# A change to a kernel

A Trainium2 kernel in raw Bass. Each change is traced through the code before it is run; then its result is given, and at the end why.

## The inputs

From the reference program:

~~~python
D_MODEL = 1024
BATCH = 1
SEQ = 2048
DEPTH = 1
DEC_BATCH = 1
DEC_SEQ = 64
PAST_LEN = 512
CHUNK = 64
Q_BLOCK = 128
MIX_WIDTH = D_MODEL
GLA_WIDTH = MIX_WIDTH // 2
GLA_HEADS = 4
GLA_DV = GLA_WIDTH // GLA_HEADS
GLA_DK = GLA_DV // 2
GLA_KEY = GLA_HEADS * GLA_DK
GATE_RANK = 16
GATE_NORM = 16.0
SB_WIDTH = MIX_WIDTH - GLA_WIDTH
SB_HEADS = 8
SB_HD = SB_WIDTH // SB_HEADS
D_FF = 4 * D_MODEL
EPS = 1e-6
SPLITS = (GLA_KEY, GLA_KEY, GLA_WIDTH, GLA_WIDTH, GATE_RANK, SB_WIDTH, SB_WIDTH, SB_WIDTH)
IN_COLS = sum(SPLITS)
SPLIT_IDX = [int(i) for i in np.cumsum(SPLITS)[:-1]]
kernel_name = 'gla_stickbreaking_hybrid_stream_step'
_drawn_inputs = setup_inputs
def setup_inputs(seed: int = 0) -> dict:
    key = jax.random.key(seed)
    ks = jax.random.split(key, 20)
    f32 = jnp.float32
    nrm = lambda k, s, sc: jax.random.normal(k, s, f32) * sc
    return {
        'x_prompt': nrm(ks[0], (BATCH, SEQ, D_MODEL), 1.0),
        'x_sample': nrm(ks[1], (DEC_BATCH, DEC_SEQ, D_MODEL), 1.0),
        'cache_sb_k': nrm(ks[2], (DEPTH, DEC_BATCH, PAST_LEN, SB_HEADS, SB_HD), 1.0),
        'cache_sb_v': nrm(ks[3], (DEPTH, DEC_BATCH, PAST_LEN, SB_HEADS, SB_HD), 1.0),
        'state_gla': nrm(ks[4], (DEPTH, DEC_BATCH, GLA_HEADS, GLA_DK, GLA_DV), 0.5),
        'norm1_g': 1.0 + nrm(ks[5], (DEPTH, D_MODEL), 0.02),
        'w_in': nrm(ks[6], (DEPTH, D_MODEL, IN_COLS), D_MODEL ** -0.5),
        'w_a2': nrm(ks[7], (DEPTH, GATE_RANK, GLA_KEY), GATE_RANK ** -0.5),
        'b_a2': nrm(ks[8], (DEPTH, GLA_KEY), 0.1),
        'q_norm_g': 1.0 + nrm(ks[9], (DEPTH, SB_HD), 0.02),
        'k_norm_g': 1.0 + nrm(ks[10], (DEPTH, SB_HD), 0.02),
        'gla_norm_g': 1.0 + nrm(ks[11], (DEPTH, GLA_DV), 0.02),
        'w_out': nrm(ks[12], (DEPTH, MIX_WIDTH, D_MODEL), MIX_WIDTH ** -0.5),
        'norm2_g': 1.0 + nrm(ks[13], (DEPTH, D_MODEL), 0.02),
        'w_up': nrm(ks[14], (DEPTH, D_MODEL, D_FF), D_MODEL ** -0.5),
        'w_down': nrm(ks[15], (DEPTH, D_FF, D_MODEL), D_FF ** -0.5),
    }
def setup_inputs(seed=0):
    import zlib
    import numpy as np
    out = dict(_drawn_inputs(seed))
    spreads = {}
    factors = {'q_norm_g': 52.858, 'gla_norm_g': 6.638, 'norm2_g': 3.265}
    for name, (base, spread) in spreads.items():
        noise = np.random.default_rng([zlib.crc32(name.encode()), seed]).standard_normal(out[name].shape)
        drawn = base * np.exp(spread * noise) if base else spread * noise
        out[name] = __import__('jax').numpy.asarray(drawn.astype(out[name].dtype))
    for name, factor in factors.items():
        out[name] = (out[name] * factor).astype(out[name].dtype)
    return out
~~~

## The kernel

This version passes the check below. Parts that the changes do not touch are left out, as marked.

~~~python
from collections import namedtuple
from contextlib import ExitStack
import concourse.bass as bass
from concourse import mybir
F32 = mybir.dt.float32
F32R = mybir.dt.float32r
ALU = mybir.AluOpType
ACT = mybir.ActivationFunctionType
AX = mybir.AxisListType
P = 128
D = 1024
KC = D // P
# ... lines 13 to 17 left out
GLA_HEADS, DK, DV = 4, 64, 128
SB_HEADS, HD = 8, 64
# ... lines 20 to 22 left out
EPS = 1e-6
NEG = -(2.0 ** 100)
CHUNK = 64
LEVELS = (32, 16, 8, 4, 2, 1)
# ... lines 27 to 29 left out
FULL_BLOCKS = 3
BT = 4
LAST_BT = TILES - FULL_BLOCKS * BT
class Pool:
# ... lines 34 to 38 left out
        done = self.ctx.__exit__(*a)
# ... lines 40 to 43 left out
    def sb(self, name, shape, dt=F32):
        return self.ctx.enter_context(self.nc.sbuf_tensor(f"{self.tag}_{name}", shape, dt))
    def ps(self, name, shape, dt=F32):
        return self.ctx.enter_context(self.nc.psum_tensor(f"{self.tag}_{name}", shape, dt))
    def sem(self, name):
        self.semaphores.append(self.nc.alloc_semaphore(f"{self.tag}_{name}"))
# ... lines 50 to 54 left out
def raw(ap):
    return ap.bitcast(F32)
# ... lines 57 to 67 left out
def phase_project(nc, x, cache_k, norm_g, w_in, w_a2, b_a2, qg, kg, ident, qT, kT, new_k, new_v, gqk, gv, sgate, la):
    with Pool(nc, "pj") as m:
        idt = m.sb("idt", [P, P])
        gb = m.sb("gb", [P, D])
        g64 = m.sb("g64", [P, 2, HD])
        wa2 = m.sb("wa2", [32, 256])
        half_pow = m.sb("half_pow", [P, SB_HEADS])
# ... lines 75 to 77 left out
        xh = m.sb("xh", [P, KC, LAST_BT * P], F32R)
        xl = m.sb("xl", [P, KC, LAST_BT * P], F32R)
# ... lines 80 to 106 left out
        s_x, s_sq, s_r1, s_rx, s_xn = m.sems("x", 2), m.sem("sq"), m.sem("r1"), m.sem("rx"), m.sem("xn")
# ... lines 108 to 122 left out
        Q_, K_, V_, GATE_, LAST_ = 0, 1, 2, 3, 5
        TX_USES = 3 * BT + 2
        BANKS, RING = 4, 2
# ... lines 126 to 277 left out
            def high_halves(b, j):
                act.wait_ge(s_pj, b * NG * BT + min(j + 1, BT))
                for a in range(2):
                    act.wait_ge(s_tx, b * TX_USES + 2 * j + a + 1)
                    act.activation(xh[:, 4 * a:4 * a + 4, j * P:(j + 1) * P],
                                   tx[:, a].rearrange("p (c k) -> p c k", k=P), ACT.Copy).then_inc(s_xh, 1)
# ... lines 284 to 543 left out
NL = len(LEVELS)
# ... lines 545 to 548 left out
def phase_gla(nc, gqk, gv, sgate, la, gla_g, state_in, ident, sum_mats, end_mat, score_mask, mix, new_state):
    with Pool(nc, "gl") as m:
        idt = m.sb("idt", [P, P])
# ... lines 552 to 555 left out
        gb = m.sb("gb", [P, GLA_HEADS, DV])
        half_pow = m.sb("half_pow", [P, GLA_HEADS])
# ... lines 558 to 723 left out
        def _(act):
# ... lines 725 to 728 left out
            def slot(h, p, stages, sample):
# ... lines 730 to 734 left out
                if 1 in stages:
# ... lines 736 to 739 left out
                    act.activation(qkT[:, p, 0:2], pt[:, 0:2 * P].rearrange("p (c k) -> p c k", k=P), ACT.Copy,
                                   scale=DK ** -0.5).then_inc(s_trq, 1)
# ... lines 742 to 749 left out
        def _(dve):
# ... lines 751 to 754 left out
            def new_states(h, p, t, c, sample):
                dve.wait_ge(s_ua, 2 * t + c + 1)
                for a in range(2):
                    src = st[:, p, c, a]
                    dst = st[:, p, 1, a] if c == 0 else st[:, 1 - p, 0, a]
                    end = NL * P + CHUNK * c + CHUNK - 1
# ... lines 761 to 767 left out
            def level_sums(t, pair):
                for i in range(NL):
                    for e in range(2):
# ... lines 771 to 776 left out
                        part = sm[:, hd, i * CHUNK:(i + 1) * CHUNK].rearrange("p (n l) -> p n l", l=LEVELS[i])
# ... lines 778 to 822 left out
        def _(pool):
# ... lines 824 to 826 left out
            def slot(h, p, stages, sample):
# ... lines 828 to 842 left out
                if 3 in stages:
                    pool.wait_ge(s_on, t2 + 1)
                    pool.wait_ge(s_md[p2], 16 * h2)
                    pool.tensor_tensor(mo[:, p2], on[:], sgg[:, p2], ALU.mult).then_inc(s_mo, 1)
                if 2 in stages:
# ... lines 848 to 851 left out
                    pool.tensor_tensor(sgg[:, p1], sg[:, p1], gb[:].rearrange("p h d -> p (h d)"), ALU.mult).then_inc(s_sgg, 1)
            pipeline(pool, slot)
NB = FULL_BLOCKS + 1
NTS = [BT] * FULL_BLOCKS + [LAST_BT]
TOKENS = [BT * P] * FULL_BLOCKS + [BT * P + DEC]
W = LAST_BT * P
FG = 256
# ... lines 859 to 865 stand in the diff
Job = namedtuple("Job", "block heads keys sample")
Unit = namedtuple("Unit", "job e h tile n lo first last")
def attention_jobs():
    jobs = []
    for b in range(NB):
        jobs += [Job(b, (h,), BT * (b + 1), False) for h in range(SB_HEADS)]
    jobs += [Job(NB - 1, (h, h + 1), PAST // P + 1, True) for h in range(0, SB_HEADS, 2)]
    return jobs
def attention_units(jobs):
    units = []
    for k, job in enumerate(jobs):
        for e, h in enumerate(job.heads):
            for i in range(1 if job.sample else BT):
                n = job.keys if job.sample else BT * job.block + i + 1
                hi = n
                while hi > 0:
                    lo = (hi - 1) // UT * UT
                    units.append(Unit(k, e, h, BT if job.sample else i, hi - lo, lo, hi == n, lo == 0))
                    hi = lo
    return units
def dense_order():
    for j in range(BT):
        yield "mix", 0, 0, j
    for b in range(NB):
        nt = NTS[b]
# ... lines 891 to 901 stand in the diff
            for j in range(nt):
                yield "down", b, g, j
                if b + 1 < NB and g == NFG - 2 and j < 2:
                    yield "mix", b + 1, 0, j
# ... lines 906 to 919 stand in the diff
        self.use, self.start, self.end = {}, [], []
        self.u_end, self.d_end = [], []
        at = 0.0
        def bank(key, cost):
            self.use[key] = len(self.end)
            self.start.append(at)
            self.end.append(at + cost)
            return at + cost
        for kind, b, g, j in dense_order():
            if kind in ("mix", "hid"):
                for a in range(2):
                    at = bank((kind, b, j, a), 4 * T_TR)
            elif kind == "out":
# ... lines 933 to 950 stand in the diff
        self.region = [(-100e3, 0.0)] + [(last[b], first[b + 1]) for b in range(NB - 1)]
    def full(self, *key):
        return self.use[key] + 1
    def done(self, *key):
        return self.end[self.use[key]]
    def begun(self, *key):
        return self.start[self.use[key]]
class Streams:
    def __init__(self, *streams):
        self.streams = [[next(s), s] for s in streams]
    def to(self, pos):
        while self.streams:
            s = min(self.streams, key=lambda x: x[0])
            if s[0] > pos:
                break
            at = next(s[1], None)
            if at is None:
                self.streams.remove(s)
            else:
                s[0] = at
def weave(plan, ranges, streams, parts):
    for b in range(NB):
        lo, hi = plan.region[b]
        first, n = ranges[b]
        slots = n + 5
        for i in range(slots):
            s = i - 1
            def unit(k):
                return first + s - k if 0 <= s - k < n else None
            for k, part in enumerate(parts):
                part(unit)
                streams.to(lo + (hi - lo) * (i + (k + 1) / len(parts)) / slots - 1.0)
    streams.to(plan.total + 1e9)
def phase_stream(nc, qT, kT, new_v, cache_v, ident, diag_mask, mix, x, w_out, norm_g, w_up, w_down, y):
    plan = Plan()
# ... lines 986 to 1000 left out
    with Pool(nc, "st") as m:
        idt = m.sb("idt", [P, P])
# ... lines 1003 to 1005 left out
        gb = m.sb("gb", [P, D])
        half_pow = m.sb("half_pow", [P, 1])
        kt = m.sb("kt", [P, 2, NK * P], F32R)
        qh = m.sb("qh", [P, 2, BT * P], F32R)
        ql = m.sb("ql", [P, 2, BT * P], F32R)
# ... lines 1011 to 1017 stand in the diff
        mg = m.sb("mg", [P, 2, 512])
# ... lines 1019 to 1026 stand in the diff
        dr = m.sb("dr", [P, FC, D])
        dh = m.sb("dh", [P, FC, D], F32R)
        dl = m.sb("dl", [P, FC, D], F32R)
        th = m.sb("th", [P, 2, FC, W], F32R)
        tl = m.sb("tl", [P, 2, FC, W], F32R)
        z = m.ps("z", [P, 2, 512])
        tp = m.ps("tp", [P, 512])
        po = m.ps("po", [P, 512])
        dp = m.ps("dp", [P, BANKS, 512])
        names = ("c", "cr", "cs", "z", "ab", "ex", "ln", "sp", "ss", "gt", "sc", "w", "tr", "wt", "pv", "of")
        s_c, s_cr, s_cs, s_z, s_ab, s_ex, s_ln, s_sp, s_ss, s_gt, s_sc, s_w, s_tr, s_wt, s_pv, s_of = [m.sem(n) for n in names]
        s_kq, s_v = m.sems("kq", 2), m.sems("v", 2)
        names = ("full", "fd", "hi", "ur", "uh", "ul", "dr", "dh", "dl", "rl", "th", "sr", "sq", "msq", "rs", "hn")
        (s_full, s_fd, s_hi, s_ur, s_uh, s_ul, s_dr, s_dh, s_dl, s_rl, s_th, s_sr, s_sq, s_msq, s_rs, s_hn) = [m.sem(n) for n in names]
# ... lines 1041 to 1050 stand in the diff
        def _(sp):
            sp.dma_start(idt[:], ident).then_inc(s_c, 16)
            sp.dma_start(dm[:], diag_mask).then_inc(s_c, 16)
            sp.dma_start(gb[:], bcast_rows(norm_g, D)).then_inc(s_c, 16)
            def load_kq(k):
                job, p = jobs[k], k % 2
# ... lines 1057 to 1059 left out
                for e, h in enumerate(job.heads):
                    key0, q0 = (SEQ, SEQ) if job.sample else (0, job.block * BT * P)
                    sp.dma_start(raw(kt[:, p, e * job.keys * P:(e + 1) * job.keys * P]), kT[h][:, key0:key0 + job.keys * P]).then_inc(s_kq[p], 16)
# ... lines 1063 to 1066 left out
            def load_v(k):
# ... lines 1068 to 1070 left out
                for e, h in enumerate(job.heads):
                    cols = slice(h * HD, (h + 1) * HD)
                    if job.sample:
                        at = e * job.keys
                        sp.dma_start(v[:, p, at:at + PAST // P], cache_v[:, cols].rearrange("(t p) c -> p t c", p=P)).then_inc(s_v[p], 16)
                        sp.dma_start(v[0:DEC, p, at + PAST // P], new_v[SEQ:SEQ + DEC, cols]).then_inc(s_v[p], 16)
                    else:
                        sp.dma_start(v[:, p, 0:job.keys], new_v[0:job.keys * P, cols].rearrange("(t p) c -> p t c", p=P)).then_inc(s_v[p], 16)
            def up_loads():
                for b in range(NB):
                    for k in range(UGENS):
                        i = b * UGENS + k
# ... lines 1083 to 1090 stand in the diff
                        i = b * DGENS + k
                        yield -80e3 if i == 0 else gen_start(plan.d_end, i - 1)
                        if i:
                            sp.wait_ge(s_dl, 2 * i)
                        if k <= OG // 2:
                            src = w_out[:, 2 * k * FG:(2 * k + 1) * FG] if k < OG // 2 else w_up[:, 0:FG]
                            sp.dma_start(dr8, src.rearrange("(c p) n -> p c n", p=P)).then_inc(s_dr, 16)
                        else:
                            f = k - OG // 2 - 1
                            sp.dma_start(dr[:], w_down[f * FG:(f + 1) * FG, :].rearrange("(c p) n -> p c n", p=P)).then_inc(s_dr, 16)
            def mix_loads():
                for b in range(NB):
                    for j in range(NTS[b]):
# ... lines 1104 to 1107 left out
                        else:
                            pb, pj = (b, j - 2) if j >= 2 else (b - 1, NTS[b - 1] + j - 2)
# ... lines 1110 to 1148 left out
        def _(pe):
# ... lines 1150 to 1152 left out
            def logits(u):
# ... lines 1154 to 1165 left out
                mm = pe.matmul(dst, ql[:, p, q0:q0 + P], keys, start=False, stop=not un.first)
                if un.first:
                    mm = pe.matmul(z[:, u % 2, (un.n - 1) * P:un.n * P], idr[:], dmr[:], start=False, stop=True)
                mm.then_inc(s_z, 1)
            def transposes(u):
                pe.wait_ge(s_w, u + 1)
# ... lines 1172 to 1178 stand in the diff
                p = un.job % 2
                tt = tiles_done[u]
                if u == job_first[un.job]:
                    pe.wait_ge(s_v[p], v_need[un.job])
                if un.first and tt >= 1:
                    pe.wait_ge(s_of, tt)
                pe.wait_ge(s_wt, u + 1)
                for c in range(un.n):
                    mm = pe.matmul(po[:, tt % 2 * HD:(tt % 2 + 1) * HD], wt[:, u % 3, c * P:(c + 1) * P],
                                   v[:, p, un.e * jobs[un.job].keys + un.lo + c],
                                   start=(un.first and c == 0), stop=(un.last and c == un.n - 1))
                mm.then_inc(s_pv, 1)
            def free(k):
                if k >= BANKS:
                    pe.wait_ge(s_fd, k - BANKS + 1)
            def mix_tile(b, j):
                t = rows_before[b] + j
                for a2 in range(2):
# ... lines 1197 to 1203 left out
                    src = mg[:, t % 2] if a2 == 0 else ms[:, j]
                    for c in range(4):
                        mm = pe.transpose(dp[:, k % BANKS, c * P:(c + 1) * P], src[:, c * P:(c + 1) * P], idt[:])
                    mm.then_inc(s_full, 1)
            def out_tile(b, gg, j):
# ... lines 1209 to 1217 left out
                hi, lo = (uh, ul) if gg % 2 else (dh8, dl8)
                n = 0
                for q, (xx, ww) in enumerate(((xh, hi), (xh, lo), (xl, hi))):
                    for c in range(KC):
                        if n:
                            yield plan.start[k] + n * T_256
                        mm = pe.matmul(dp[:, k % BANKS, 0:FG], xx[:, c, j * P:(j + 1) * P], ww[:, c, :],
                                       start=(q == 0 and c == 0), stop=(q == 2 and c == KC - 1))
                        n += 1
                mm.then_inc(s_full, 1)
            def hid_tile(b, j):
                for a2 in range(2):
                    k = plan.use["hid", b, j, a2]
                    yield plan.start[k]
                    free(k)
                    if a2 == 0:
# ... lines 1234 to 1250 stand in the diff
                    n = 0
                    for q, (ww, xx) in enumerate(((hi, xh), (hi, xl), (lo, xh))):
                        for c in range(KC):
                            yield plan.start[ks[0]] + n * cost
                            n += 1
                            for k, (at, size) in zip(ks, cuts):
                                if q == 0 and c == 0:
                                    free(k)
                                mm = pe.matmul(dp[:, k % BANKS, 0:size], ww[:, c, f * P:(f + 1) * P], xx[:, c, at:at + size],
                                               start=(q == 0 and c == 0), stop=(q == 2 and c == KC - 1))
                                if q == 2 and c == KC - 1:
                                    mm.then_inc(s_full, 1)
            def down_tile(b, gg, j):
                p = gg % 2
                for n in range(2):
                    k = plan.use["down", b, gg, j, n]
# ... lines 1267 to 1276 stand in the diff
                            at += 1
                            mm = pe.matmul(dp[:, k % BANKS, :], tt[:, p, f, j * P:(j + 1) * P], ww[:, f, n * 512:(n + 1) * 512],
                                           start=(q == 0 and f == 0), stop=(q == 2 and f == FC - 1))
                    mm.then_inc(s_full, 1)
            def dense():
                for kind, b, gg, j in dense_order():
                    if kind == "mix":
                        yield from mix_tile(b, j)
                    elif kind == "out":
# ... lines 1286 to 1291 stand in the diff
                        yield from down_tile(b, gg, j)
            def part0(u):
# ... lines 1294 to 1304 stand in the diff
            act.preload_act_table_set("natural_log_exp_and_others")
            act.wait_ge(s_c, 48)
            act.activation(idr[:], idt[:], ACT.Copy).then_inc(s_cr, 1)
            act.activation(dmr[:], dm[:], ACT.Copy).then_inc(s_cr, 1)
            def absolute(u):
# ... lines 1310 to 1314 left out
            def softplus(u):
                n = units[u].n * P
                act.wait_ge(s_ab, u + 1)
                act.activation(a[:, u % 2, 0:n], a[:, u % 2, 0:n], ACT.Exp, scale=-1.0).then_inc(s_ex, 1)
                act.wait_ge(s_ex, u + 1)
                act.activation(a[:, u % 2, 0:n], a[:, u % 2, 0:n], ACT.Ln, bias=1.0).then_inc(s_ln, 1)
# ... lines 1321 to 1329 stand in the diff
                    act.wait_ge(s_ur, 16 * (i + 1))
                    if i:
                        act.wait_ge(s_full, plan.u_end[i - 1])
                        act.wait_ge(s_ul, 2 * i)
                    for k in range(2):
                        c = slice(4 * k, 4 * k + 4)
                        act.activation(uh[:, c], ur[:, c], ACT.Copy).then_inc(s_uh, 1)
            def down_splits():
                for i in range(NB * DGENS):
                    yield gen_start(plan.d_end, i)
                    act.wait_ge(s_dr, 16 * (i + 1))
                    if i:
                        act.wait_ge(s_full, plan.d_end[i - 1])
                        act.wait_ge(s_dl, 2 * i)
                    for k in range(2):
                        act.activation(dh[:, k], dr[:, k], ACT.Copy).then_inc(s_dh, 1)
            def high_halves():
                for kind, b, _, j in dense_order():
                    if kind in ("mix", "hid"):
                        for a2 in range(2):
                            k = plan.use[kind, b, j, a2]
                            yield plan.end[k]
                            act.wait_ge(s_full, k + 1)
                            act.activation(xh[:, 4 * a2:4 * a2 + 4, j * P:(j + 1) * P],
                                           dp[:, k % BANKS].rearrange("p (c k) -> p c k", k=P), ACT.Copy).then_inc(s_hi, 1)
# ... lines 1355 to 1383 stand in the diff
            def part1(u):
                if u(1) is not None:
                    weights(u(1))
# ... lines 1387 to 1393 stand in the diff
            dve.memset(raw(tl[:, :, :, TOKENS[-1]:W]), 0.0).then_inc(s_cs, 1)
            dve.wait_ge(s_c, 48)
            def negated_softplus(u):
                un = units[u]
                n = un.n * P
                dve.wait_ge(s_ln, u + 1)
# ... lines 1400 to 1406 stand in the diff
                else:
                    dve.wait_ge(s_sp, u + 1)
                    dve.wait_ge(s_sc, u)
                    dve.tensor_tensor(top, ssum[:], a[:, u % 2, n - 1:n], ALU.subtract).then_inc(s_gt, 1)
            def scan(u):
# ... lines 1412 to 1428 left out
            def output(u):
                un = units[u]
                if un.last:
                    tt = tiles_done[u]
# ... lines 1433 to 1437 left out
            def low_halves():
                n = 0
                for kind, b, _, j in dense_order():
                    if kind in ("mix", "hid"):
                        for a2 in range(2):
# ... lines 1443 to 1447 left out
                            dve.tensor_tensor(xl[:, c, j * P:(j + 1) * P], dp[:, k % BANKS].rearrange("p (c k) -> p c k", k=P),
                                              raw(xh[:, c, j * P:(j + 1) * P]), ALU.subtract).then_inc(s_fd, 1)
            def residuals():
                for b in range(NB):
                    for gg in range(OG):
                        for j in range(NTS[b]):
                            k = plan.use["out", b, gg, j]
                            yield plan.end[k]
                            dve.wait_ge(s_full, k + 1)
                            if gg == 0:
                                dve.wait_ge(s_x[j], 16 * (b + 1 if j < BT else 1))
                            part = ya[:, j, gg * FG:(gg + 1) * FG]
                            dve.tensor_tensor(part, part, dp[:, k % BANKS, 0:FG], ALU.add).then_inc(s_fd, 1)
            def normed():
# ... lines 1462 to 1483 stand in the diff
                        for j in range(NTS[b]):
                            for n in range(2):
                                k = plan.use["down", b, gg, j, n]
                                yield plan.end[k]
                                dve.wait_ge(s_full, k + 1)
                                dve.wait_ge(s_fd, plan.full("down", b, gg - 1, j, n) if gg else plan.full("out", b, OG - 1, j))
                                part = ya[:, j, n * 512:(n + 1) * 512]
                                dve.tensor_tensor(part, part, dp[:, k % BANKS], ALU.add).then_inc(s_fd, 1)
            def part0(u):
                if u(2) is not None:
                    transposed(u(2))
            def part1(u):
                if u(0) is not None:
                    negated_softplus(u(0))
            def part2(u):
                if u(0) is not None:
                    scan(u(0))
                if u(3) is not None:
                    output(u(3))
            weave(plan, ranges, Streams(low_halves(), residuals(), normed(), hidden(), sums()), (part0, part1, part2))
        @block.gpsimd
        def _(pool):
            pool.memset(half_pow[:], -0.5).then_inc(s_cs, 1)
            def up_rests():
                for i in range(NB * UGENS):
                    for k in range(2):
# ... lines 1510 to 1512 left out
                        pool.tensor_tensor(ul[:, c], ur[:, c], raw(uh[:, c]), ALU.subtract).then_inc(s_ul, 1)
            def down_rests():
                for i in range(NB * DGENS):
                    for k in range(2):
                        yield gen_start(plan.d_end, i)
                        pool.wait_ge(s_dh, 2 * i + k + 1)
                        pool.tensor_tensor(dl[:, k], dr[:, k], raw(dh[:, k]), ALU.subtract).then_inc(s_dl, 1)
            def scales():
# ... lines 1521 to 1532 stand in the diff
    same = j // CHUNK == t // CHUNK
    cols, masks = [], []
    for half in LEVELS:
        block = t // (2 * half) * (2 * half)
        mid = block + half
        is_right = t >= mid
        cols.append(np.where(is_right, (j >= mid) & (j <= t), (j > t) & (j < mid)))
# ... lines 1540 to 1543 left out
    end = same & (j > t)
    return [np.ascontiguousarray(a, np.float32) for a in (np.concatenate(cols, 1), end, np.concatenate(masks, 1))]
def layer(nc, x, ck, cv, state_in, norm1, w_in, w_a2, b_a2, qg, kg, gla_g, w_out, norm2, w_up, w_down,
          ident, diag_mask, sum_mats, end_mat, score_mask, y, new_k, new_v, new_state):
    def scratch(name, *shape):
        return nc.dram_tensor(name, shape, F32, kind="Internal").ap()
# ... lines 1550 to 1557 left out
def kernel(**inputs):
# ... lines 1559 to 1575 left out
    args = [nc.dram_tensor(name, a.shape, _mybir.dt.from_np(a.dtype), kind="ExternalInput").ap() for name, a in arrays.items()]
    outs = {"y": (SEQ + DEC, D), "new_k": (SEQ + DEC, 512), "new_v": (SEQ + DEC, 512), "new_state": (2, GLA_HEADS, DK, DV)}
    for name, shape in outs.items():
        args.append(nc.dram_tensor(f"out_{name}", shape, F32, kind="ExternalOutput").ap())
# ... lines 1580 to 1586 left out
~~~

## The check

Each version is built for the chip and then run in the instruction-level simulator with its race detector on. The run must end, and the outputs must be finite and agree with the reference within bounds. A version can fail by a data race, a semaphore race, a deadlock, NaN or inf, wrong values, a read of memory that it has not written, or a refusal by the build. The simulator fills memory that was never written with NaN and refuses most reads of bytes that still belong to an earlier tile. The race detector takes semaphore waits and drains, with what follows from them, as order. Queue order serves between TensorE's matmuls and transposes, except in the row-tile case below; on another engine it does not order a compute instruction's write after an earlier compute instruction's read, whatever the distance. It also counts as data races, when nothing orders them, two engines on one PSUM bank and 32-partition quadrant, reads included; two matmuls from different row tiles of one tiling mode into one bank and quadrant; and two Pool instructions in which different Q7 cores both read or both write the same 16 partitions, the cores being counted from each operand's start partition. A wait on an engine's compute instruction covers its earlier compute instructions. Most reads of SBUF or PSUM bytes last written under another tensor's name are refused, padding included.

## Change 1, to the kernel above

~~~diff
--- before.py
+++ after.py
@@ -859,7 +859,7 @@
 FC = FG // P
 NFG = D_FF // FG
 OG = D // FG
-UGENS, DGENS = OG // 2 + NFG - 1, OG // 2 + 1 + NFG
+UGENS, DGENS = OG // 2 + NFG, OG // 2 + NFG
 BANKS = 4
 UT = 4
 NK = BT * FULL_BLOCKS + BT
@@ -891,11 +891,15 @@
         for g in range(OG):
             for j in range(nt):
                 yield "out", b, g, j
-                if g == OG - 1 and j >= 2:
-                    yield "hid", b, 0, j - 2
-        for j in range(nt - 2, nt):
-            yield "hid", b, 0, j
+                if g == OG - 1 and j >= 3:
+                    yield "hid", b, 0, j - 3
+        yield "hid", b, 0, nt - 3
         yield "up", b, 0, 0
+        yield "hid", b, 0, nt - 2
+        yield "hid", b, 0, nt - 1
+        yield "up", b, 0, 1
+        yield "up", b, 0, 2
+        yield "up", b, 0, 3
         for g in range(NFG):
             if g + 1 < NFG:
                 yield "up", b, g + 1, 0
@@ -906,14 +910,20 @@
                 if b + 1 < NB and g == NFG - 1 and j + 2 < NTS[b + 1]:
                     yield "mix", b + 1, 0, j + 2
 def on_u(kind, g):
-    return g % 2 == 1 if kind == "out" else g > 0 if kind == "up" else False
+    return g % 2 == 1 if kind == "out" else g > 0 if kind == "up" else g == NFG - 1
 def up_gen(kind, b, g):
-    return b * UGENS + (g // 2 if kind == "out" else OG // 2 + g - 1)
+    return b * UGENS + (g // 2 if kind == "out" else OG // 2 + g - 1 if kind == "up" else UGENS - 1)
 def down_gen(kind, b, g):
     return b * DGENS + (g // 2 if kind == "out" else OG // 2 if kind == "up" else OG // 2 + 1 + g)
-def up_cuts(b):
+def up_cuts(b, g):
     n = TOKENS[b]
+    if g == 0:
+        return [(0, 2 * P), (2 * P, n - 2 * P)]
     return [(0, n)] if n <= 512 else [(0, n // 2), (n // 2, n // 2)]
+def up_banks(b, g):
+    cuts = range(len(up_cuts(b, g)))
+    return [(f, i) for i in cuts for f in range(FC)] if g == 0 else [(f, i) for f in range(FC) for i in cuts]
+CHAIN = 3000.0
 T_MM, T_256, T_512, T_TR = 13.0, 120.0, 227.0, 110.0
 class Plan:
     def __init__(self):
@@ -933,18 +943,25 @@
                 at = bank((kind, b, g, j), 3 * KC * T_256)
                 if j == NTS[b] - 1:
                     (self.u_end if on_u(kind, g) else self.d_end).append(len(self.end))
+            elif kind == "up" and g == 0:
+                if j == 0:
+                    at += CHAIN
+                f, i = up_banks(b, g)[j]
+                at = bank((kind, b, g, f, i), 3 * KC * (up_cuts(b, g)[i][1] / 2.4 + T_MM))
+                if j == 3:
+                    self.d_end.append(len(self.end))
             elif kind == "up":
                 for f in range(FC):
-                    cost = 3 * KC * sum(n / 2.4 + T_MM for _, n in up_cuts(b))
-                    for i, _ in enumerate(up_cuts(b)):
+                    cost = 3 * KC * sum(n / 2.4 + T_MM for _, n in up_cuts(b, g))
+                    for i, _ in enumerate(up_cuts(b, g)):
                         end = bank((kind, b, g, f, i), cost)
                     at = end
-                (self.u_end if on_u(kind, g) else self.d_end).append(len(self.end))
+                self.u_end.append(len(self.end))
             else:
                 for n in range(2):
                     at = bank((kind, b, g, j, n), 3 * FC * T_512)
                 if j == NTS[b] - 1:
-                    self.d_end.append(len(self.end))
+                    (self.u_end if on_u(kind, g) else self.d_end).append(len(self.end))
         self.total = at
         first = [self.start[self.use["mix", b, 0, 0]] for b in range(NB)]
         last = [self.end[self.use["mix", b, 1 if b else BT - 1, 1]] for b in range(NB)]
@@ -1011,7 +1028,6 @@
         v = m.sb("v", [P, 2, NK, HD])
         a = m.sb("a", [P, 2, 512])
         g = m.sb("g", [P, 2, 512])
-        w = m.sb("w", [P, 2, 512])
         ssum = m.sb("ssum", [P, 1])
         wt = m.sb("wt", [P, 3, 512])
         ms = m.sb("ms", [P, LAST_BT, 512])
@@ -1019,8 +1035,8 @@
         xh = m.sb("xh", [P, KC, W], F32R)
         xl = m.sb("xl", [P, KC, W], F32R)
         ya = m.sb("ya", [P, LAST_BT, D])
-        hn = m.sb("hn", [P, 2, D])
-        ss = m.sb("ss", [P, 2, 3])
+        hn = m.sb("hn", [P, 3, D])
+        ss = m.sb("ss", [P, 3, 3])
         ur = m.sb("ur", [P, KC, FG])
         uh = m.sb("uh", [P, KC, FG], F32R)
         ul = m.sb("ul", [P, KC, FG], F32R)
@@ -1041,10 +1057,17 @@
         s_mg, s_x, s_yo = m.sems("mg", 2), m.sems("x", LAST_BT), m.sems("yo", LAST_BT)
         block = m.block()
         rows_before = [sum(NTS[:b]) for b in range(NB + 1)]
-        cuts_before = [sum(NFG * FC * len(up_cuts(i)) for i in range(b)) for b in range(NB + 1)]
+        cuts_before = [[sum(FC * len(up_cuts(i, q)) for i in range(b) for q in range(NFG)) +
+                        sum(FC * len(up_cuts(b, q)) for q in range(g)) for g in range(NFG)] for b in range(NB)]
+        uh2, ul2, ur2 = [t[:].rearrange("p c n -> p (c n)").rearrange("p (f n) -> p f n", n=D) for t in (uh, ul, ur)]
         dr8, dh8, dl8 = [t[:].rearrange("p f n -> p (f n)").rearrange("p (c n) -> p c n", n=FG) for t in (dr, dh, dl)]
         def outs_done(b):
             return tiles_done[ranges[b][0] + ranges[b][1]]
+        def chain_start(b, j, after):
+            at = plan.done("out", b, OG - 1, j)
+            if j >= 3:
+                at = max(at, plan.done("hid", b, j - 3, 1))
+            return min(at + after, plan.begun("hid", b, j, 0))
         def gen_start(end, i):
             return -60e3 if i == 0 else plan.end[end[i - 1] - 1]
         @block.sync
@@ -1083,8 +1106,11 @@
                         yield -80e3 if i == 0 else gen_start(plan.u_end, i - 1)
                         if i:
                             sp.wait_ge(s_ul, 2 * i)
-                        src = w_out[:, (2 * k + 1) * FG:(2 * k + 2) * FG] if k < OG // 2 else w_up[:, (k + 1 - OG // 2) * FG:(k + 2 - OG // 2) * FG]
-                        sp.dma_start(ur[:], src.rearrange("(c p) n -> p c n", p=P)).then_inc(s_ur, 16)
+                        if k == UGENS - 1:
+                            sp.dma_start(ur2, w_down[(NFG - 1) * FG:, :].rearrange("(c p) n -> p c n", p=P)).then_inc(s_ur, 16)
+                        else:
+                            src = w_out[:, (2 * k + 1) * FG:(2 * k + 2) * FG] if k < OG // 2 else w_up[:, (k + 1 - OG // 2) * FG:(k + 2 - OG // 2) * FG]
+                            sp.dma_start(ur[:], src.rearrange("(c p) n -> p c n", p=P)).then_inc(s_ur, 16)
             def down_loads():
                 for b in range(NB):
                     for k in range(DGENS):
@@ -1172,7 +1198,7 @@
                 if u >= 1:
                     pe.wait_ge(s_wt, u)
                 for c in range(units[u].n):
-                    mm = pe.transpose(tp[:, c * P:(c + 1) * P], w[:, u % 2, c * P:(c + 1) * P], idt[:])
+                    mm = pe.transpose(tp[:, c * P:(c + 1) * P], g[:, u % 2, c * P:(c + 1) * P], idt[:])
                 mm.then_inc(s_tr, 1)
             def values(u):
                 un = units[u]
@@ -1234,17 +1260,33 @@
                         pe.wait_ge(s_hn, rows_before[b] + j + 1)
                     for c in range(4):
                         q = 4 * a2 + c
-                        mm = pe.transpose(dp[:, k % BANKS, c * P:(c + 1) * P], hn[:, j % 2, q * P:(q + 1) * P], idt[:])
+                        mm = pe.transpose(dp[:, k % BANKS, c * P:(c + 1) * P], hn[:, j % 3, q * P:(q + 1) * P], idt[:])
                     mm.then_inc(s_full, 1)
+            def first_up_part(b, part):
+                f, i = up_banks(b, 0)[part]
+                at, size = up_cuts(b, 0)[i]
+                k = plan.use["up", b, 0, f, i]
+                cost = (plan.end[k] - plan.start[k]) / (3 * KC)
+                yield plan.start[k]
+                free(k)
+                if part == 0:
+                    pe.wait_ge(s_dl, 2 * (down_gen("up", b, 0) + 1))
+                if f == 0:
+                    pe.wait_ge(s_fd, plan.full("hid", b, NTS[b] - 1 if i else 1, 1))
+                n = 0
+                for q, (ww, xx) in enumerate(((dh8, xh), (dh8, xl), (dl8, xh))):
+                    for c in range(KC):
+                        if n:
+                            yield plan.start[k] + n * cost
+                        n += 1
+                        mm = pe.matmul(dp[:, k % BANKS, 0:size], ww[:, c, f * P:(f + 1) * P], xx[:, c, at:at + size],
+                                       start=(q == 0 and c == 0), stop=(q == 2 and c == KC - 1))
+                mm.then_inc(s_full, 1)
             def up_tile(b, gg):
-                cuts = up_cuts(b)
-                if gg == 0:
-                    yield plan.begun("up", b, gg, 0, 0)
-                    pe.wait_ge(s_fd, plan.full("hid", b, NTS[b] - 1, 1))
-                    pe.wait_ge(s_dl, 2 * (down_gen("up", b, 0) + 1))
-                else:
-                    pe.wait_ge(s_ul, 2 * (up_gen("up", b, gg) + 1))
-                hi, lo = (uh, ul) if gg else (dh8, dl8)
+                cuts = up_cuts(b, gg)
+                yield plan.begun("up", b, gg, 0, 0)
+                pe.wait_ge(s_ul, 2 * (up_gen("up", b, gg) + 1))
+                hi, lo = uh, ul
                 for f in range(FC):
                     ks = [plan.use["up", b, gg, f, i] for i in range(len(cuts))]
                     cost = (plan.end[ks[0]] - plan.start[ks[0]]) / (3 * KC)
@@ -1267,10 +1309,14 @@
                     yield plan.start[k]
                     free(k)
                     if j == 0 and n == 0:
-                        pe.wait_ge(s_dl, 2 * (down_gen("down", b, gg) + 1))
-                        pe.wait_ge(s_fd, plan.full("up", b, gg, FC - 1, len(up_cuts(b)) - 1))
+                        if on_u("down", gg):
+                            pe.wait_ge(s_ul, 2 * (up_gen("down", b, gg) + 1))
+                        else:
+                            pe.wait_ge(s_dl, 2 * (down_gen("down", b, gg) + 1))
+                        pe.wait_ge(s_fd, plan.full("up", b, gg, FC - 1, len(up_cuts(b, gg)) - 1))
+                    hi, lo = (uh2, ul2) if on_u("down", gg) else (dh, dl)
                     at = 0
-                    for q, (tt, ww) in enumerate(((th, dh), (th, dl), (tl, dh))):
+                    for q, (tt, ww) in enumerate(((th, hi), (th, lo), (tl, hi))):
                         for f in range(FC):
                             if at:
                                 yield plan.start[k] + at * T_512
@@ -1286,6 +1332,8 @@
                         yield from out_tile(b, gg, j)
                     elif kind == "hid":
                         yield from hid_tile(b, j)
+                    elif kind == "up" and gg == 0:
+                        yield from first_up_part(b, j)
                     elif kind == "up":
                         yield from up_tile(b, gg)
                     else:
@@ -1294,11 +1342,11 @@
                 if u(2) is not None:
                     transposes(u(2))
             def part1(u):
+                if u(3) is not None:
+                    values(u(3))
+            def part2(u):
                 if u(-1) is not None:
                     logits(u(-1))
-            def part2(u):
-                if u(3) is not None:
-                    values(u(3))
             weave(plan, ranges, Streams(dense()), (part0, part1, part2))
         @block.scalar
         def _(act):
@@ -1321,9 +1369,7 @@
             def weights(u):
                 n = units[u].n * P
                 act.wait_ge(s_sc, u + 1)
-                if u >= 2:
-                    act.wait_ge(s_tr, u - 1)
-                act.activation(w[:, u % 2, 0:n], g[:, u % 2, 0:n], ACT.Exp, scale=-1.0).then_inc(s_w, 1)
+                act.activation(g[:, u % 2, 0:n], g[:, u % 2, 0:n], ACT.Exp, scale=-1.0).then_inc(s_w, 1)
             def up_splits():
                 for i in range(NB * UGENS):
                     yield gen_start(plan.u_end, i)
@@ -1355,29 +1401,29 @@
             def squares():
                 for b in range(NB):
                     for j in range(NTS[b]):
-                        yield min(plan.done("out", b, OG - 1, j) + 600.0, plan.begun("hid", b, j, 0))
+                        yield chain_start(b, j, 600.0)
                         act.wait_ge(s_fd, plan.full("out", b, OG - 1, j))
-                        if j >= 2:
-                            act.wait_ge(s_full, plan.full("hid", b, j - 2, 1))
+                        if j >= 3:
+                            act.wait_ge(s_full, plan.full("hid", b, j - 3, 1))
                         elif b:
                             act.wait_ge(s_full, plan.full("hid", b - 1, NTS[b - 1] - 1, 1))
-                        act.activation(hn[:, j % 2], ya[:, j], ACT.Square, accum_out=ss[:, j % 2, 0:1]).then_inc(s_sq, 1)
+                        act.activation(hn[:, j % 3], ya[:, j], ACT.Square, accum_out=ss[:, j % 3, 0:1]).then_inc(s_sq, 1)
             def hidden():
                 for b in range(NB):
                     for gg in range(NFG):
-                        for f in range(FC):
-                            for i, (at, size) in enumerate(up_cuts(b)):
-                                k = plan.use["up", b, gg, f, i]
-                                u = dp[:, k % BANKS, 0:size]
-                                yield plan.end[k]
-                                act.wait_ge(s_full, k + 1)
-                                act.activation(u, u, ACT.Relu).then_inc(s_rl, 1)
-                                act.wait_ge(s_rl, cuts_before[b] + (gg * FC + f) * len(up_cuts(b)) + i + 1)
-                                if f == 0 and i == 0 and (b or gg >= 2):
-                                    pb, pg = (b, gg - 2) if gg >= 2 else (b - 1, NFG + gg - 2)
-                                    act.wait_ge(s_full, plan.full("down", pb, pg, NTS[pb] - 1, 1))
-                                act.activation(th[:, gg % 2, f, at:at + size], u, ACT.Square).then_inc(s_th, 1)
-                                act.activation(u, u, ACT.Square).then_inc(s_sr, 1)
+                        for n, (f, i) in enumerate(up_banks(b, gg)):
+                            at, size = up_cuts(b, gg)[i]
+                            k = plan.use["up", b, gg, f, i]
+                            u = dp[:, k % BANKS, 0:size]
+                            yield plan.end[k]
+                            act.wait_ge(s_full, k + 1)
+                            act.activation(u, u, ACT.Relu).then_inc(s_rl, 1)
+                            act.wait_ge(s_rl, cuts_before[b][gg] + n + 1)
+                            if n == 0 and (b or gg >= 2):
+                                pb, pg = (b, gg - 2) if gg >= 2 else (b - 1, NFG + gg - 2)
+                                act.wait_ge(s_full, plan.full("down", pb, pg, NTS[pb] - 1, 1))
+                            act.activation(th[:, gg % 2, f, at:at + size], u, ACT.Square).then_inc(s_th, 1)
+                            act.activation(u, u, ACT.Square).then_inc(s_sr, 1)
             def part0(u):
                 if u(0) is not None:
                     softplus(u(0))
@@ -1387,7 +1433,7 @@
             def part2(u):
                 if u(-1) is not None:
                     absolute(u(-1))
-            weave(plan, ranges, Streams(up_splits(), down_splits(), high_halves(), squares(), hidden()), (part0, part1, part2))
+            weave(plan, ranges, Streams(hidden(), high_halves(), squares(), up_splits(), down_splits()), (part0, part1, part2))
         @block.vector
         def _(dve):
             dve.memset(raw(th[:, :, :, TOKENS[-1]:W]), 0.0).then_inc(s_cs, 1)
@@ -1400,7 +1446,7 @@
                 dve.scalar_tensor_tensor(out=a[:, u % 2, 0:n], in0=z[:, u % 2, 0:n], scalar=0.0, in1=a[:, u % 2, 0:n],
                                          op0=ALU.min, op1=ALU.subtract).then_inc(s_sp, 1)
                 if u >= 2:
-                    dve.wait_ge(s_w, u - 1)
+                    dve.wait_ge(s_tr, u - 1)
                 top = g[:, u % 2, n - 1:n]
                 if un.first:
                     dve.memset(top, -NEG).then_inc(s_gt, 1)
@@ -1462,22 +1508,22 @@
                 for b in range(NB):
                     for j in range(NTS[b]):
                         t = rows_before[b] + j
-                        yield min(plan.done("out", b, OG - 1, j) + 3500.0, plan.begun("hid", b, j, 0))
+                        yield chain_start(b, j, 3500.0)
                         dve.wait_ge(s_rs, t + 1)
-                        dve.scalar_tensor_tensor(out=hn[:, j % 2], in0=ya[:, j], scalar=ss[:, j % 2, 2:3], in1=gb[:],
+                        dve.scalar_tensor_tensor(out=hn[:, j % 3], in0=ya[:, j], scalar=ss[:, j % 3, 2:3], in1=gb[:],
                                                  op0=ALU.mult, op1=ALU.mult).then_inc(s_hn, 1)
             def hidden():
                 for b in range(NB):
                     for gg in range(NFG):
-                        for f in range(FC):
-                            for i, (at, size) in enumerate(up_cuts(b)):
-                                k = plan.use["up", b, gg, f, i]
-                                n = cuts_before[b] + (gg * FC + f) * len(up_cuts(b)) + i + 1
-                                yield plan.end[k]
-                                dve.wait_ge(s_th, n)
-                                dve.wait_ge(s_sr, n)
-                                dve.tensor_tensor(tl[:, gg % 2, f, at:at + size], dp[:, k % BANKS, 0:size],
-                                                  raw(th[:, gg % 2, f, at:at + size]), ALU.subtract).then_inc(s_fd, 1)
+                        for i, (f, cut) in enumerate(up_banks(b, gg)):
+                            at, size = up_cuts(b, gg)[cut]
+                            k = plan.use["up", b, gg, f, cut]
+                            n = cuts_before[b][gg] + i + 1
+                            yield plan.end[k]
+                            dve.wait_ge(s_th, n)
+                            dve.wait_ge(s_sr, n)
+                            dve.tensor_tensor(tl[:, gg % 2, f, at:at + size], dp[:, k % BANKS, 0:size],
+                                              raw(th[:, gg % 2, f, at:at + size]), ALU.subtract).then_inc(s_fd, 1)
             def sums():
                 for b in range(NB):
                     for gg in range(NFG):
@@ -1521,12 +1567,12 @@
                 for b in range(NB):
                     for j in range(NTS[b]):
                         t = rows_before[b] + j
-                        yield min(plan.done("out", b, OG - 1, j) + 1700.0, plan.begun("hid", b, j, 0))
+                        yield chain_start(b, j, 1700.0)
                         pool.wait_ge(s_cs, 3)
                         pool.wait_ge(s_sq, t + 1)
-                        pool.tensor_scalar(ss[:, j % 2, 1:2], ss[:, j % 2, 0:1], 1.0 / D, EPS, ALU.mult, ALU.add).then_inc(s_msq, 1)
+                        pool.tensor_scalar(ss[:, j % 3, 1:2], ss[:, j % 3, 0:1], 1.0 / D, EPS, ALU.mult, ALU.add).then_inc(s_msq, 1)
                         pool.wait_ge(s_msq, t + 1)
-                        pool.tensor_tensor(ss[:, j % 2, 2:3], ss[:, j % 2, 1:2], half_pow[:], ALU.pow).then_inc(s_rs, 1)
+                        pool.tensor_tensor(ss[:, j % 3, 2:3], ss[:, j % 3, 1:2], half_pow[:], ALU.pow).then_inc(s_rs, 1)
             weave(plan, ranges, Streams(up_rests(), down_rests(), scales()), (lambda u: None,))
 def gla_constants(np):
     j, t = np.arange(P)[:, None], np.arange(P)[None, :]
~~~

### Trace

1. The hunks, in order.
- `UGENS, DGENS`: both become `OG//2 + NFG`; `dense_order` moves the `hid` tiles and issues "up" group 0 as four parts.
- `on_u`, `up_gen`, `up_cuts(b, g)`, `up_banks`, `CHAIN`: the last "down" group moves to the `u` buffers, and group 0 is cut at 256 tokens.
- `Plan`: new bank keys and generation ends.
- SBUF: `w` goes, `hn` and `ss` get three slots.
- `cuts_before` by group, views `uh2, ul2, ur2`, `chain_start`.
- `up_loads`: last generation takes `w_down`.
- PE: transposes read `g`; `first_up_part`; `down_tile` weights; `values` before `logits`.
- ACT: `weights` in place in `g`; `squares`, `hidden`, stream order.
- DVE: wait on `s_tr`; `normed`, `hidden`. Pool: `scales`.

2. Sizes: `NFG` = 16, `OG` = 4, `FC` = 2. `LAST_BT` is 5, since `TOKENS[-1]` = 576 needs a fifth tile, so `NTS` = 4, 4, 4, 5. Both generation counts are 18. On `u`: out 1 and 3 are k = 0, 1; up 1 to 15 are k = 2 to 16; down 15 is k = 17. On `d`: out 0 and 2 are 0, 1; up 0 is 2; down 0 to 14 are 3 to 17. `up_gen` and `down_gen` give these numbers. `u_end` and `d_end` are appended in the same order, because up 15 is issued before down 14 and the `d` entry of up 0 is appended at `j == 3`. The counts agree.

3. Does the last `u` load match its users? `ur2` is [128, 2, 1024] over the 2048 elements of `ur`; `w_down[15*256:]` gives c = 2, n = 1024. ACT and Pool split by `c = 4k..4k+3`, which is 1024 elements, exactly row f = k of `uh2`. At k = 16 the `w_up` slice starts at 15·256, the last group. `down_tile` waits `s_ul >= 2*(18b+18)`, the final rest of that generation. ACT's overwrite of `uh` waits `s_full >= u_end[i-1]` and `s_ul >= 2i`; Pool's write of `ul` follows `s_uh`. Reuse is closed by these waits.

4. Could generation order deadlock? Gen 17 is split at the end of up 15 and used after down 14. The next block's first `u` generation waits for down 15 and is used after out 0. The next block's first `d` generation waits for down 14. Every wait points to an earlier plan position, and `Streams.to` issues by position; equal positions on ACT now put `hidden` and `high_halves`, which free banks, ahead of the splits. No cycle appears. SP's left-out weave cannot be checked.

5. Bank order. For nt = 4, the tail is out 3, hid 0, hid 1, up parts 0, hid 2, hid 3, up parts 1, 2, 3. For nt = 5, it is out 3, hid 0, out 4, hid 1, hid 2, part 0, hid 3, hid 4, parts 1 to 3. Every tile appears once. `up_banks(b, 0)` is (0,0), (1,0), (0,1), (1,1), and `Plan`, PE, ACT and DVE all use it. Ends rise with bank number (the paired cuts of later groups stay in one stream), so `s_fd` still counts banks in order and `free(k)` holds with four banks.

6. Does group 0 read `xh`, `xl` too early? Part 0 has f = 0, i = 0, columns 0 to 255, tiles 0 and 1, and waits `plan.full("hid", b, 1, 1)`. Part 1 has the same columns. Part 2 is f = 0, i = 1 and waits for the last `hid` tile; columns 256 to 511 or 575. Part 3 follows on the PE queue, and so does `up_tile` for later groups, which dropped no wait it needs. Sizes are 256 and 320, within a bank. `s_dl` is awaited in part 0 for the whole `d` generation 2.

7. `hidden` counters: group 0 has 4 cuts; others have 2, or 4 in the last block. `cuts_before[0][1]` = 4, `[0][2]` = 6, `[1][0]` = 34. ACT's `s_rl` wait and DVE's `s_th`, `s_sr` waits use n + 1 after these, matching the increments. The `th` slot reuse waits at the first part for down gg-2, and later parts follow it. `down_tile` waits on `up, FC-1, last cut`, which is part 3 in group 0.

8. `hn` and `ss` with three slots: tile 3 writes slot 0 after `s_full` of hid 0; tile 4 writes slot 1 after hid 1. Tiles 0 to 2 of a later block wait for the prior block's last `hid`. A `hid` transpose follows `s_hn`, hence `s_rs`, `s_msq` and `s_sq`, so all readers of an `ss` slot are covered. Positions with nt = 4, T = end of out 0: hid 0 spans T+8640 to T+9520; tile 3's square is at T+10120, its normed at T+13020, and hid 3 begins later at about T+17152. No stall cycle.

9. In-place `g`. `weights(u)` reads and writes `g[u%2]` after `s_sc >= u+1`; PE transposes after `s_w >= u+1`. DVE's next write of that slot, `top` at u+2, waits `s_tr >= u+1`, which covers transposes(u). Could that wait deadlock? At DVE slot u, `transposed(u-2)` comes in part 0 and consumes the same transposes, so nothing later is demanded. Does anything read `g` after the exponent? The carry goes through `ssum`, which `negated_softplus` reads after `s_sc >= u`, so it is complete by then on the printed lines; the body of `scan` is left out.

10. `values` before `logits` on PE: values(s-3) needs `s_wt` from DVE slot s-1 and `s_of` from at most that slot. Those need logits of s-1, issued in PE slot s-2. logits(s+1) is still issued before ACT's `absolute(s+1)` has to complete, both at part 2. No cycle.

11. Space: `w` frees 4096 bytes, `hn` takes 4096, `ss` grows 24 to 36. With three left-out tiles taken as 512 bytes each, the total is about 210,988 bytes, or 211,072 with small tiles padded to 32. The Trainium skill gives about 208 KiB usable (212,992), so it fits. All operands keep their engines and dtypes.

12. Forecast: no printed line yields a fault. The riskiest new access is the in-place exponent in `g`, closed by `dve.wait_ge(s_tr, u - 1)` and the `s_sc` wait; the remaining doubt is the unseen `scan` and the SP weave. The version should pass.

Verdict before the run: it passes the check (chance of passing: 82 in 100).

### Result

The version passed the check. It also gave the right result on a Trainium2 chip.

## Why change 1 passed

A near version deadlocked:

~~~text
DeadlockException: Deadlock detected!
simulate(): machine quiescent with 11 timeline(s) still parked — deadlock:
  Core 0: ACT waits for PE, PE waits for ACT.
  The program has branches, so an instruction said to be still to come may never run.
  Core 0: ACT is stuck at I-24281 (Activation, kernel.py:1408): st_full (Sem120) is 413 and must be >= 414. PE I-14377 (Matmult, kernel.py:1259) would add 1, but comes 8 instructions after I-14368, where PE is stuck; 432 more instructions would add to it.
[cut]
~~~

From that version to this one (the hunks that bear on the fault; 4 others are left out):

~~~diff
--- before.py
+++ after.py
@@ -1037,6 +1036,6 @@
         xl = m.sb("xl", [P, KC, W], F32R)
         ya = m.sb("ya", [P, LAST_BT, D])
-        hn = m.sb("hn", [P, 2, D])
-        ss = m.sb("ss", [P, 2, 3])
+        hn = m.sb("hn", [P, 3, D])
+        ss = m.sb("ss", [P, 3, 3])
         ur = m.sb("ur", [P, KC, FG])
         uh = m.sb("uh", [P, KC, FG], F32R)
@@ -1065,4 +1064,9 @@
         def outs_done(b):
             return tiles_done[ranges[b][0] + ranges[b][1]]
+        def chain_start(b, j, after):
+            at = plan.done("out", b, OG - 1, j)
+            if j >= 3:
+                at = max(at, plan.done("hid", b, j - 3, 1))
+            return min(at + after, plan.begun("hid", b, j, 0))
         def gen_start(end, i):
             return -60e3 if i == 0 else plan.end[end[i - 1] - 1]
@@ -1257,5 +1261,5 @@
                     for c in range(4):
                         q = 4 * a2 + c
-                        mm = pe.transpose(dp[:, k % BANKS, c * P:(c + 1) * P], hn[:, j % 2, q * P:(q + 1) * P], idt[:])
+                        mm = pe.transpose(dp[:, k % BANKS, c * P:(c + 1) * P], hn[:, j % 3, q * P:(q + 1) * P], idt[:])
                     mm.then_inc(s_full, 1)
             def first_up_part(b, part):
@@ -1400,11 +1402,11 @@
                 for b in range(NB):
                     for j in range(NTS[b]):
-                        yield min(plan.done("out", b, OG - 1, j) + 600.0, plan.begun("hid", b, j, 0))
+                        yield chain_start(b, j, 600.0)
                         act.wait_ge(s_fd, plan.full("out", b, OG - 1, j))
-                        if j >= 2:
-                            act.wait_ge(s_full, plan.full("hid", b, j - 2, 1))
+                        if j >= 3:
+                            act.wait_ge(s_full, plan.full("hid", b, j - 3, 1))
                         elif b:
                             act.wait_ge(s_full, plan.full("hid", b - 1, NTS[b - 1] - 1, 1))
-                        act.activation(hn[:, j % 2], ya[:, j], ACT.Square, accum_out=ss[:, j % 2, 0:1]).then_inc(s_sq, 1)
+                        act.activation(hn[:, j % 3], ya[:, j], ACT.Square, accum_out=ss[:, j % 3, 0:1]).then_inc(s_sq, 1)
             def hidden():
                 for b in range(NB):
@@ -1507,7 +1509,7 @@
                     for j in range(NTS[b]):
                         t = rows_before[b] + j
-                        yield min(plan.done("out", b, OG - 1, j) + 3500.0, plan.begun("hid", b, j, 0))
+                        yield chain_start(b, j, 3500.0)
                         dve.wait_ge(s_rs, t + 1)
-                        dve.scalar_tensor_tensor(out=hn[:, j % 2], in0=ya[:, j], scalar=ss[:, j % 2, 2:3], in1=gb[:],
+                        dve.scalar_tensor_tensor(out=hn[:, j % 3], in0=ya[:, j], scalar=ss[:, j % 3, 2:3], in1=gb[:],
                                                  op0=ALU.mult, op1=ALU.mult).then_inc(s_hn, 1)
             def hidden():
@@ -1566,10 +1568,10 @@
                     for j in range(NTS[b]):
                         t = rows_before[b] + j
-                        yield min(plan.done("out", b, OG - 1, j) + 1700.0, plan.begun("hid", b, j, 0))
+                        yield chain_start(b, j, 1700.0)
                         pool.wait_ge(s_cs, 3)
                         pool.wait_ge(s_sq, t + 1)
-                        pool.tensor_scalar(ss[:, j % 2, 1:2], ss[:, j % 2, 0:1], 1.0 / D, EPS, ALU.mult, ALU.add).then_inc(s_msq, 1)
+                        pool.tensor_scalar(ss[:, j % 3, 1:2], ss[:, j % 3, 0:1], 1.0 / D, EPS, ALU.mult, ALU.add).then_inc(s_msq, 1)
                         pool.wait_ge(s_msq, t + 1)
-                        pool.tensor_tensor(ss[:, j % 2, 2:3], ss[:, j % 2, 1:2], half_pow[:], ALU.pow).then_inc(s_rs, 1)
+                        pool.tensor_tensor(ss[:, j % 3, 2:3], ss[:, j % 3, 1:2], half_pow[:], ALU.pow).then_inc(s_rs, 1)
             weave(plan, ranges, Streams(up_rests(), down_rests(), scales()), (lambda u: None,))
 def gla_constants(np):
~~~

The easiest place to break is `squares()` on ACT. It waits for PE's `hid` transposes, while PE's woven attention work needs ACT. The rule comes from the code: an in-order engine must not reach a wait ahead of work that its producer needs.

In the near version tile 2 shared a two-slot `hn` with tile 0. Its Square sat at `plan.done("out", b, OG - 1, j) + 600.0`, yet waited for `plan.full("hid", b, j - 2, 1)`. The new `dense_order` puts hid 0 after out 3, which costs 2880.

Counting banks gives 202 through block 0's share and 396 by block 2. Its 16 out tiles fill 396 to 411, so hid 0 takes 412 and 413, and its second half is awaited as 414. That is the message's number. PE is parked before that half, likely in attention work that needs ACT operations queued behind the Square; the message cuts off PE's wait.

Now `if j >= 3:` with slots `j % 3` frees tile 2 of that wait, and `at = max(at, plan.done("hid", b, j - 3, 1))` places tile 3's Square after hid 0. The in-place exponent in `g` frees the 4096 bytes that the third `hn` slot takes.

The trace in hindsight. Step 8 decided it: its recounted positions hold, with hid 0 ending at T+9520, tile 3's Square at T+10120 and hid 3 starting near T+17152. It closes the very risk that the near version met, though it does not single it out as the riskiest; step 12 names the in-place `g` instead. The space sum of 210,988 bytes recounts, given three left-out tiles at a guessed 512 bytes each. Steps 4, 9 and 12 left the SP weave and the body of `scan` open; the passing run settles these for the check, and the chip gave the right result.

To carry over. When a reordered schedule moves a consumer later, recompute where each engine's buffer-reuse wait falls in its queue relative to that consumer. Check that the waiting engine has already issued everything the consumer's engine needs first.
